# A change to a kernel

A Trainium2 kernel in Tile for eight cores. Each change is traced through the code before it is run; then its result is given, and at the end why.

## The inputs

From the reference program:

~~~python
D_MODEL = 1024
BATCH = 1
SEQ = 512
DEPTH = 2
GRID_W = 64
N_MIXERS = 2
NA_HEADS = 16
NA_HEAD_DIM = D_MODEL // NA_HEADS
NA_ROWS_MAX = 8
NA_KW = 16
NA_QB = 16
NA_KC = NA_QB + NA_KW
NEG_INF = -1e30
RW_HEAD = 64
RW_HEADS = D_MODEL // RW_HEAD
RW_DECAY_LORA = max(32, int(round(1.8 * D_MODEL ** 0.5 / 32)) * 32)
RW_ICLR_LORA = max(32, int(round(1.8 * D_MODEL ** 0.5 / 32)) * 32)
RW_GATE_LORA = max(32, int(round(0.6 * D_MODEL ** 0.8 / 32)) * 32)
RW_GN_EPS = 64e-5
D_FF = 2816
LN_EPS = 1e-5
DN_ALPHA = (2 * DEPTH) ** 0.25
DN_BETA = (8 * DEPTH) ** -0.25
kernel_name = "hybrid_natten_rwkv7_macaron_deepnorm"
_drawn_inputs = setup_float32
def setup_float32(seed: int = 0) -> dict:
    key = jax.random.key(0)
    ks = iter(jax.random.split(key, 32))
    D, F = D_MODEL, D_FF
    n_a = (DEPTH + 1) // 2
    n_b = DEPTH // 2
    nrm = lambda shape, s: jax.random.normal(next(ks), shape, jnp.float32) * s
    return {
        'x': nrm((BATCH, SEQ, D), 1.0),
        'ffn_w_in': nrm((DEPTH, 2, D, 2 * F), D ** -0.5),
        'ffn_w_out': nrm((DEPTH, 2, F, D), F ** -0.5 * DN_BETA),
        'ln_g': 1.0 + nrm((DEPTH, 3, D), 0.02),
        'ln_b': nrm((DEPTH, 3, D), 0.02),
        'na_w_qkv': nrm((n_a, D, 3 * D), D ** -0.5),
        'na_b_qkv': nrm((n_a, 3 * D), 0.02),
        'na_rpb': nrm((n_a, NA_HEADS, 2 * NA_ROWS_MAX - 1, 2 * NA_KW - 1), 0.02),
        'na_w_o': nrm((n_a, D, D), D ** -0.5 * DN_BETA),
        'na_b_o': nrm((n_a, D), 0.02),
        'rw_mix': jax.random.uniform(next(ks), (n_b, 6, D), jnp.float32),
        'rw_w_rkv': nrm((n_b, 3, D, D), D ** -0.5),
        'rw_w0': jax.random.uniform(next(ks), (n_b, 2, D), jnp.float32, -6.0, 0.0),
        'rw_w1': nrm((n_b, 2, D, RW_DECAY_LORA), D ** -0.5),
        'rw_w2': nrm((n_b, 2, RW_DECAY_LORA, D), 0.5 * RW_DECAY_LORA ** -0.5),
        'rw_a0': nrm((n_b, 2, D), 0.1),
        'rw_a1': nrm((n_b, 2, D, RW_ICLR_LORA), D ** -0.5),
        'rw_a2': nrm((n_b, 2, RW_ICLR_LORA, D), 0.5 * RW_ICLR_LORA ** -0.5),
        'rw_g1': nrm((n_b, D, RW_GATE_LORA), D ** -0.5),
        'rw_g2': nrm((n_b, RW_GATE_LORA, D), RW_GATE_LORA ** -0.5),
        'rw_k_k': 0.85 + nrm((n_b, D), 0.02),
        'rw_k_a': 1.0 + nrm((n_b, D), 0.02),
        'rw_r_k': nrm((n_b, RW_HEADS, RW_HEAD), 0.1),
        'rw_lnx_g': 1.0 + nrm((n_b, D), 0.02),
        'rw_lnx_b': nrm((n_b, D), 0.02),
        'rw_w_out': nrm((n_b, D, D), D ** -0.5 * DN_BETA),
    }
def setup_float32(seed=0):
    import zlib
    import numpy as np
    out = dict(_drawn_inputs(seed))
    spreads = {}
    factors = {'na_b_qkv': 6.971,
     'na_rpb': 33.338,
     'na_b_o': 3.519,
     'rw_w1': 8.0,
     'rw_w2': 8.0,
     'rw_a0': 7.185,
     'rw_k_k': 64.0,
     'rw_k_a': 8.0,
     'rw_lnx_g': 28.653,
     'rw_lnx_b': 27.211}
    for name, (base, spread) in spreads.items():
        noise = np.random.default_rng([zlib.crc32(name.encode()), seed]).standard_normal(out[name].shape)
        drawn = base * np.exp(spread * noise) if base else spread * noise
        out[name] = __import__('jax').numpy.asarray(drawn.astype(out[name].dtype))
    for name, factor in factors.items():
        out[name] = (out[name] * factor).astype(out[name].dtype)
    return out
def setup_inputs():
    return {k: jnp.asarray(v).astype(jnp.bfloat16) for k, v in setup_float32(0).items()}
~~~

## The kernel

This version passes the check below. Parts that the changes do not touch are left out, as marked.

~~~python
import math
from concourse import mybir
import concourse.bass as bass
BF = mybir.dt.bfloat16
F32 = mybir.dt.float32
ACT = mybir.ActivationFunctionType
ALU = mybir.AluOpType
AX = mybir.AxisListType
C8 = ("core_a", "core_b", "hbm")
G8 = [list(range(8))]
ALPHA = 4 ** 0.25
LN_EPS = 1e-5
# ... lines 13 to 32 left out
def kernel(tc, ins, outs):
# ... lines 34 to 36 left out
    with (
        tc.sbuf_pool(name="wt", bufs=1) as wp,
        tc.sbuf_pool(name="cst", bufs=1) as cp,
# ... lines 40 to 42 left out
    ):
        def bank(dt=F32, n=512):
            return pp.tile([128, n], dt, tag="ps", name="ps")
        flip = [0]
        def evac(o, i, eng=None):
            if eng is None:
                eng = "av"[flip[0] % 2]
                flip[0] += 1
            if eng == "v":
                nc.vector.tensor_copy(o, i)
            else:
                nc.scalar.copy(o, i)
# ... lines 55 to 60 left out
        def after_(i, after, why="order"):
            if after is not None:
                tc.add_manual_dep(i.ins, after.ins.name, SYNC, reason=why)
            return i
        def dma(o, i, after=None):
            return after_(nc.sync.dma_start(out=o, in_=i), after, "load order")
        wz = cp.tile([128, 512], BF, name="wz")
        nc.vector.memset(wz[:], 0.0)
        def warm(n, src=None):
            ps = bank()
            src = wz[:] if src is None else src
            for _ in range(n):
                nc.tensor.matmul(ps[:, 0:src.shape[-1]], wz[:, 0:128], src, start=True, stop=True)
        warm(6)
        ident_f = cp.tile([128, 128], F32, name="ident_f")
# ... lines 76 to 82 stand in the diff
        def load_win(l, s, after=None):
            src = ins["ffn_w_in"][l, s]
            w_in[l, s] = []
            for q in range(4):
                t = wp.tile([128, 2, 2, 352], BF, name=f"win{l}{s}{q}", tag=f"win{q}", bufs=2)
# ... lines 88 to 90 left out
        def load_wout(l, s, after=None):
            t = wp.tile([128, 3, 1024], BF, name=f"wout{l}{s}", tag="wout", bufs=2)
            dma(t[:, 0:2, :], ins["ffn_w_out"][l, s, 0:256, :].rearrange("(m p) n -> p m n", p=128), after)
            dma(t[0:96, 2, :], ins["ffn_w_out"][l, s, 256:352, :], after)
            w_out[l, s] = t
# ... lines 96 to 104 left out
        load_wout(0, 0)
# ... lines 106 to 117 left out
        rpb_row = cp.tile([1, 1008], BF, name="rpbrow")
        nc.gpsimd.memset(rpb_row[:], 0.0)
        rpb_d = nc.dram_tensor("rpb_pad", [1008], BF)
        vcr = cp.tile([9, 128], BF, name="vcr")
        def load_vcr(after):
            dma(vcr[0:2], ins["rw_w0"][0], after)
            dma(vcr[2:4], ins["rw_a0"][0], after)
            for i, nm in enumerate(["rw_k_k", "rw_k_a"]):
                dma(vcr[4 + i:5 + i], ins[nm][:, :], after)
            dma(vcr[6:7], ins["rw_r_k"].rearrange("a h n -> a (h n)"), after)
            for i, nm in enumerate(["rw_lnx_g", "rw_lnx_b"]):
                dma(vcr[7 + i:8 + i], ins[nm][:, :], after)
# ... lines 130 to 132 left out
        xo = op1.tile([128, 8, 2, 32], F32, name="xo")
        def x_half(h):
            for t in (2 * h, 2 * h + 1):
                ps = bank(BF, 1024)
                pv = ps[:].rearrange("p (j t) -> p j t", j=8)
                for j in range(8):
                    nc.tensor.transpose(pv[:, j, :], xin[t][:, j * 128:(j + 1) * 128], ident[:])
                r0 = (t % 2) * 4
                for jj in range(2):
# ... lines 142 to 148 stand in the diff
        nc.gpsimd.memset(ones_d[:], 1.0 / 1024)
        lnf = cp.tile([128, 2, 2, 3, 8], F32, name="lnf")
        mxf = cp.tile([128, 59], F32, name="mxf")
        vf = cp.tile([128, 9], F32, name="vf")
        def setup_rows():
            ps = bank(BF, 1024)
            nc.tensor.transpose(ps[:, 0:96], lnr[:], ident[0:96, 0:96])
            nc.tensor.transpose(ps[:, 128:187], mxr[:], ident[0:59, 0:59])
            nc.vector.tensor_copy(lnf[:].rearrange("p a b c j -> p (a b c j)"), ps[:, 0:96])
            nc.vector.tensor_copy(mxf[:], ps[:, 128:187])
        def setup_rows2():
            ps = bank(BF, 1024)
            nc.tensor.transpose(ps[:, 0:9], vcr[:], ident[0:9, 0:9])
            nc.vector.tensor_copy(vf[:], ps[:, 0:9])
        def rsqrt(v, shape, pool, nm):
            I32 = mybir.dt.int32
            a, b, c = 0.37518978, -1.25150762, 1.8763188
            y = pool.tile(shape, F32, name=nm + "y", tag=nm + "y")
            t = pool.tile(shape, F32, name=nm + "t", tag=nm + "t")
            nc.vector.tensor_scalar(y[:].bitcast(I32), v[:].bitcast(I32), -0.5, float(0x5F3759DF), op0=ALU.mult, op1=ALU.add)
            nc.vector.scalar_tensor_tensor(t[:], y[:], math.sqrt(a), y[:], op0=ALU.mult, op1=ALU.mult)
            nc.vector.tensor_tensor(t[:], t[:], v[:], ALU.mult)
# ... lines 171 to 186 stand in the diff
            nc.scalar.activation(zz[:, :, 1, :], z[:], ACT.Square)
            nc.vector.tensor_copy(zz[:, :, 0, :], z[:])
            return z, zz
        def ln_b(l, s, state, h, xbf):
            with tc.high_priority(offset=150):
                return ln_b_(l, s, state, h, xbf)
        def ln_b_(l, s, state, h, xbf):
            T = 32
            z, zz = state
            xr = xo[:, :, h, :]
            st = bank()
            for j in range(8):
                nc.tensor.matmul(st[:, 0:2 * T], ones_d[:], zz[:, j].rearrange("p a t -> p (a t)"), start=(j == 0), stop=(j == 7))
# ... lines 200 to 202 left out
            nc.scalar.activation(m2[:], st[:, 0:T], ACT.Square)
            nc.scalar.copy(mu[:], st[:, 0:T])
            nc.vector.scalar_tensor_tensor(v[:], m2[:], -1.0, st[:, T:2 * T], op0=ALU.mult, op1=ALU.add)
            nc.vector.tensor_scalar(v[:], v[:], 0.0, LN_EPS, op0=ALU.max, op1=ALU.add)
            gb = lnf[:, 0, l, s, :].rearrange("p (j o) -> p j o", o=1).to_broadcast([128, 8, T])
            bb = lnf[:, 1, l, s, :].rearrange("p (j o) -> p j o", o=1).to_broadcast([128, 8, T])
            nc.gpsimd.tensor_tensor(z[:], z[:], mu[:].rearrange("p (o t) -> p o t", o=1).to_broadcast([128, 8, T]), ALU.subtract)
# ... lines 210 to 212 left out
            nc.vector.tensor_tensor(t[:], z[:], rstd[:].rearrange("p (o t) -> p o t", o=1).to_broadcast([128, 8, T]), ALU.mult)
            nc.vector.tensor_tensor(xbf, t[:], bb, ALU.add)
            def update():
                b2 = lnb2[:] if (l, s) == (0, 0) else lnf[:, 1, l, s, :]
                nc.gpsimd.tensor_tensor(xr, t[:], b2.rearrange("p (j o) -> p j o", o=1).to_broadcast([128, 8, T]), ALU.add)
# ... lines 218 to 231 left out
        def fill(n, after):
            for _ in range(min(n, len(fills))):
                after_(fills.pop(0)(), after)
        marks = {}
        class Ffn:
            def __init__(self, l, s, final=None):
                self.l, self.s, self.final = l, s, final
                self.hT, self.recv, self.st, self.xs = {}, {}, {}, [None, None]
            def mm(self, ps, m, u, j, h, x):
# ... lines 241 to 243 left out
                marks.setdefault(("in", self.l, self.s, h), i)
                self.last = i
            def act(self, m, pg, pu, h):
# ... lines 247 to 250 left out
                nc.scalar.activation(th[0:fn], pg[0:fn, 0:256], ACT.Tanh, scale=0.5)
                nc.vector.scalar_tensor_tensor(th[0:fn], th[0:fn], 1.0, pg[0:fn, 0:256], op0=ALU.add, op1=ALU.mult)
                nc.vector.tensor_tensor(self.hT[h][0:fn, m, :], th[0:fn], pu[0:fn, 256:512], ALU.mult)
                if (self.l, self.s) in ((0, 1), (1, 0)):
                    fill(4, self.last)
                    if h == 1 and (m == 0 or (self.l, m) == (0, 1)):
                        for _ in range(2):
                            after_(fills_v.pop(0)(), self.last)
            def s1(self, h, x, ms=(0, 1, 2), mid=None):
                for m in ms:
                    ps = bank()
                    for u in range(2):
                        for j in range(8):
                            self.mm(ps, m, u, j, h, x)
                            if (u, j) == (1, 0) and m == ms[-1] and mid is not None:
                                after_(self.last, marks["sum", self.l, self.s, 0])
                        if u == 0 and m == ms[-1] and mid is not None:
                            mid()
                    self.act(m, ps, ps, h)
            def s1_first(self, x):
                pss = [[bank(), bank()] for m in range(3)]
# ... lines 272 to 278 left out
            def s2(self, h):
                wo, hT = w_out[self.l, self.s], self.hT[h]
                part = fp.tile([128, 8, 8, 32], BF, name="part", tag="part")
                pss = [bank() for _ in range(4)]
# ... lines 283 to 291 left out
                for jp in range(4):
                    ps = pss[jp]
                    for m in range(3):
                        mm(2 * jp + 1, m)
                    evac(part[:, :, jp * 2:jp * 2 + 2, :].rearrange("p s j t -> p j s t"),
                         ps[:].rearrange("p (j s t) -> p j s t", j=2, s=8))
                self.recv[h] = fp.tile([128, 8, 256], BF, name="recv", tag="recv")
# ... lines 299 to 312 stand in the diff
                upd = ln_b(l, 0 if s == 0 else 2, self.st[h], h, xbf[:])
                if self.final is None:
                    self.xs[h] = gather_x(h, xbf[:].rearrange("p j t -> p (j t)"))
                    upd()
                    return
                self.xs[h] = xbf
            def s4(self, h, after=None):
                xbf = self.xs[h]
                ot = self.final.tile([32, 1024], BF, name="ot", tag="ot", bufs=2)
                for q in range(2):
                    ps = bank(BF, 1024)
                    for j in range(4):
                        nc.tensor.transpose(ps[0:32, j * 128:(j + 1) * 128], xbf[:, q * 4 + j, :], ident[:])
                    evac(ot[:, q * 512:(q + 1) * 512], ps[0:32, 0:512], "va"[q])
                og = self.final.tile([32, 8, 1024], BF, name="og", tag="og", bufs=2)
                all_gather(og[:], ot[:])
# ... lines 329 to 341 stand in the diff
            x = gather_x(h, xbf[:].rearrange("p j t -> p (j t)"))
            upd()
            return x
        def own_proj(l, wmat, orv, loads=None):
            st = own_a(wmat, orv[:, 0], 0, ("own" + str(l), 0))
            if loads is not None:
                loads()
            x0 = own_b(l, st, 0)
            st1 = own_a(wmat, orv[:, 1], 1)
            warm(7, st[1][:].rearrange("p j a t -> p (j a t)"))
# ... lines 352 to 356 left out
        bqf = cp.tile([128, 3], F32, name="bqf")
        lnb2 = cp.tile([128, 8], F32, name="lnb2")
# ... lines 359 to 371 left out
        def att_masks():
# ... lines 373 to 377 left out
            nc.vector.tensor_scalar(cif[:], cif[:], -1.0, 15.0, op0=ALU.mult, op1=ALU.add)
# ... lines 379 to 384 left out
            nc.gpsimd.tensor_tensor(flip_id[:], flips[0][:], flips[1][:], ALU.add)
# ... lines 386 to 389 left out
            for n in range(4):
                qs = at1.tile([128, 1], F32, name=f"qs{n}")
                nc.vector.tensor_scalar(qs[:], cif[:], float(16 * n - 8), 0.0, op0=ALU.add, op1=ALU.max)
                nc.vector.tensor_scalar(qs[:], qs[:], 48.0, float(-KC0[n]), op0=ALU.min, op1=ALU.add)
# ... lines 394 to 398 left out
                nc.vector.tensor_tensor(msk[:, n, :], m1[:], d[:], ALU.add)
        def att_bias():
            for n in range(4):
                off = KC0[n] - 16 * n + 16
                for hf in range(2):
                    src = bass.AP(tensor=rpb_x[hf][:].tensor, offset=rpb_x[hf][:, off:off + 1].offset, ap=[list(rpb_x[hf][:].ap[0]), [31, 8], [1, 32]])
                    after_(nc.vector.tensor_tensor(bt[:, hf, n], src, msk[:, n:n + 1, :].to_broadcast([128, 8, 32]), ALU.add), marks["qkv", 0])
# ... lines 406 to 408 left out
        def att_qkv(h, x, us=(1, 2, 0)):
            if True:
                for u in us:
                    ps = bank()
                    for j in range(8):
                        i = nc.tensor.matmul(ps[:, 0:256].rearrange("p (r t) -> p r t", r=8), w_qkv[:, j, u, :], x[:, :, j, :],
                                             start=(j == 0), stop=(j == 7))
                        marks.setdefault(("qkv", h), i)
                    if u == 0:
                        for e in range(2):
                            pe = slice(e * 64, e * 64 + 64)
                            nc.scalar.activation(qbd[pe, h * 4:h * 4 + 4, e, :].rearrange("p n (r c) -> p n r c", r=4),
                                                 ps[pe, 0:256].rearrange("p (r n c) -> p n r c", r=4, n=4), ACT.Identity,
                                                 bias=bqf[pe, 0:1], scale=0.125)
                    elif u == 1:
                        nc.vector.tensor_scalar(kT[:, h * 256:(h + 1) * 256], ps[:, 0:256], bqf[:, 1:2], None, op0=ALU.add)
                    else:
                        for n in range(4):
                            src = ps[:, 0:256].rearrange("p (r c) -> p r c", r=4)[:, :, KC0[n]:KC0[n] + 32]
                            if n % 2 == 0:
                                nc.vector.tensor_scalar(vT[:, n, h], src, bqf[:, 2:3], None, op0=ALU.add)
                            else:
                                nc.scalar.activation(vT[:, n, h], src, ACT.Identity, bias=bqf[:, 2:3], scale=1.0)
        vw = at1.tile([128, 4, 2, 128], BF, name="vw")
        def att_v(kt):
            vps = bank(BF, 1024)
            for n in range(4):
                nc.tensor.transpose(vps[:, n * 128:(n + 1) * 128], vT[:, n, kt].rearrange("p r c -> p (r c)"), ident[:])
            evac(vw[:, :, kt, :], vps[:, 0:512].rearrange("p (n c) -> p n c", n=4), "v")
# ... lines 438 to 443 stand in the diff
                for nn in range(2):
                    n = np_ * 2 + nn
                    sv = sp[:, nn * 256:(nn + 1) * 256]
                    nc.tensor.matmul(sv, flip_id[:], bt[:, hf, n].rearrange("p r c -> p (r c)"), start=True, stop=False)
# ... lines 448 to 453 stand in the diff
                P = op1.tile([128, 2, 256], BF, name=f"P{t}")
                for nn in range(2):
                    nc.scalar.activation(P[:, nn], sp[:, nn * 256:(nn + 1) * 256], ACT.Exp, bias=nm[:, nn:nn + 1], scale=1.0,
# ... lines 457 to 466 stand in the diff
                P, rs = Ps[t], rss[t]
                nc.vector.reciprocal(rs[:], rs[:])
                tp = bank(BF, 1024)
                for nn in range(2):
                    nc.vector.tensor_scalar(P[:, nn], P[:, nn], rs[:, nn:nn + 1], None, op0=ALU.mult)
                    for kt in range(2):
# ... lines 473 to 479 stand in the diff
                        for e in range(2):
                            nc.tensor.matmul(opss[hf][e * 64:e * 64 + 64, n * 64:(n + 1) * 64], vw[:, n, kt, e * 64:e * 64 + 64],
                                             pT[:, nn * 2 + kt, e * 64:e * 64 + 64], start=(kt == 0), stop=(kt == 1))
                if np_ == 1:
# ... lines 484 to 498 stand in the diff
            return ps
        def mm_heads(o, lhsT, rhs, first=True):
            for e in HS:
                nc.tensor.matmul(o(e), lhsT(e), rhs(e), start=first, stop=True, skip_group_check=not first)
        zmark = [None]
        def zero_bank():
            ps = bank()
            zmark[0] = nc.tensor.matmul(ps[:], ident[:], zeros[:], start=True, stop=True, skip_group_check=True)
            return ps
        def c8(t):
            return t[:].rearrange("p (c t) -> p c t", t=64)
        def rwkv(f10, xbf_own, op1):
            pg1, pre = open_pool("rwpre", 1)
            xg = f10.xs
            ss = [fp.tile([128, 8, 8, 32], BF, name=f"ss{h}", tag="part") for h in range(2)]
            e31 = pre.tile([128, 17, 8], BF, name="e31")
            e0 = pre.tile([128, 17, 8], BF, name="e0")
            nc.gpsimd.memset(e31[:, 0, :], 0.0)
            nc.gpsimd.memset(e0[:, 16, :], 0.0)
            xxo = pre.tile([128, 2, 8, 32], BF, name="xxo")
            xso = pre.tile([128, 2, 8, 2], BF, name="xso")
            xsi = pre.tile([128, 2, 8, 30], BF, name="xsi")
# ... lines 521 to 523 left out
            def own_edges():
                for h in range(2):
                    nc.vector.tensor_tensor(xso[:, h, :, 0], xbf_own[:, h, :, 1], e31[:, bass.ds(pid + 8 * h, 1), :].rearrange("p o j -> p (o j)"), ALU.add)
                    nc.vector.tensor_tensor(xso[:, h, :, 1], xbf_own[:, h, :, 30], e0[:, bass.ds(pid + 8 * h + 1, 1), :].rearrange("p o j -> p (o j)"), ALU.add)
# ... lines 528 to 530 left out
            def shift_in(h, after=None):
                x, s = xg[h], ss[h]
                after_(nc.vector.tensor_tensor(s[:, 0:6, :, 1:31], x[:, 0:6, :, 0:30], x[:, 0:6, :, 2:32], ALU.add), after)
                nc.gpsimd.tensor_tensor(s[:, 6:8, :, 1:31], x[:, 6:8, :, 0:30], x[:, 6:8, :, 2:32], ALU.add)
                nc.vector.tensor_tensor(s[:, :, :, 0], e31[:, h * 8:h * 8 + 8, :], x[:, :, :, 1], ALU.add)
            def shift_out(h, r0, r1):
                x, s = xg[h], ss[h]
                nc.vector.tensor_tensor(s[:, r0:r1, :, 31], x[:, r0:r1, :, 30], e0[:, h * 8 + r0 + 1:h * 8 + r1 + 1, :], ALU.add)
            acc = {}
            def part(u, src, w, h, r0=0, r1=8, after=None):
                for j in range(8):
                    i = nc.tensor.matmul(acc[u][:, h * 256 + r0 * 32:h * 256 + r1 * 32].rearrange("p (r t) -> p r t", r=r1 - r0), w[:, u, j, :],
                                         src[h][:, r0:r1, j, :], start=False, stop=True, skip_group_check=True)
                    if j == 0:
                        after_(i, after)
# ... lines 546 to 549 left out
            def lora1(w, src, after=None):
                for m in range(4):
                    mn = 128 if m < 3 else 32
                    o = hp[0:mn, m * 64:(m + 1) * 64].rearrange("p (h t) -> p h t", h=2)
                    for j in range(8):
                        i = nc.tensor.matmul(o, w[:, j, m * 128:m * 128 + mn], src[:, :, j, :], start=False, stop=True, skip_group_check=True)
                        if m == 0 and j == 0:
                            after_(i, after)
# ... lines 558 to 565 left out
            part(2, xg, w_rkv, 0, after=marks["sum", 1, 0, 1])
            for u in (1, 0, 2):
                last = part(u, ss, rkv2, 0, 0, 7, after=marks["sum", 1, 0, 1])
            lora1(lw, xbf_own)
            for h in range(2):
                nc.vector.tensor_tensor(xsi[:, h], xbf_own[:, h, :, 0:30], xbf_own[:, h, :, 2:32], ALU.add)
# ... lines 572 to 575 left out
            hid = pre.tile([128, 4, 64], BF, name="hid")
            nc.gpsimd.memset(hid[:, 3, :], 0.0)
            sgt = pre.tile([128, 2, 64], F32, name="sgt")
            nc.scalar.activation(hid[:, 0, :], hp[:, 0:64], ACT.Tanh)
            nc.scalar.activation(sgt[:, 0, :], hp[:, 128:192], ACT.Tanh, scale=0.5)
            nc.scalar.activation(sgt[0:32, 1, :], hp[0:32, 192:256], ACT.Tanh, scale=0.5)
            nc.scalar.copy(hid[:, 1, :], hp[:, 64:128])
            nc.vector.tensor_scalar(hid[:, 2, :], sgt[:, 0, :], 0.5, 0.5, op0=ALU.mult, op1=ALU.add)
            nc.vector.tensor_scalar(hid[0:32, 3, :], sgt[0:32, 1, :], 0.5, 0.5, op0=ALU.mult, op1=ALU.add)
            ha = pre.tile([128, 8, 4, 2, 32], BF, name="ha")
# ... lines 586 to 594 left out
            kb = pre.tile([128, 512], BF, name="kb")
            ksq = pre.tile([128, 512], BF, name="ksq")
            nc.scalar.activation(ksq[:], acc[1][:], ACT.Square, scale=vf[:, 4:5])
            nps = bank()
            for i in range(4):
                nc.tensor.matmul(nps[:, i * 2:i * 2 + 2], ksq[:, i * 128:(i + 1) * 128], hsel[:], start=True, stop=True)
            sn = pre.tile([128, 8], F32, name="sn")
            nc.vector.tensor_scalar(sn[:], nps[:, 0:8], 1e-24, None, op0=ALU.max)
            rn8 = rsqrt(sn, [128, 8], pre, "kkn")
            lam = [pre.tile([128, 512], F32, name=f"lam{z}", tag=f"lam{z}") for z in range(2)]
            cum = [pre.tile([128, 512], F32, name=f"cum{z}") for z in range(2)]
            ta = [pre.tile([128, 512], BF, name=f"ta{z}") for z in range(2)]
            for z in range(2):
                ps = bank()
                nc.tensor.matmul(ps[:].rearrange("p (h r t) -> p h r t", h=2, r=8), w2z[:, z, :], hv[:, 0], start=True, stop=True)
                nc.scalar.activation(lam[z][:], ps[:], ACT.Tanh, bias=vh[:, z:z + 1], scale=0.5)
                (nc.vector, nc.gpsimd)[z].tensor_scalar(lam[z][:], lam[z][:], 1.0, -0.5 * DECAY_C, op0=ALU.add, op1=ALU.mult)
# ... lines 612 to 618 stand in the diff
                nc.scalar.activation(ta[z][:], ps[:], ACT.Tanh, bias=vh[:, 2 + z:3 + z], scale=0.5)
                nc.scalar.activation(ta[z][:], ta[z][:], ACT.Identity, bias=mhalf[:, 0:1], scale=-0.5)
            kkn = pre.tile([128, 512], BF, name="kkn")
            for u in (0, 2):
                if u == 2:
# ... lines 624 to 626 left out
            def tr64(src, rhs=None):
                if rhs is not None:
                    ps = bank()
                    for c in range(8):
                        mm_heads(lambda e: ps[e, c * 64:(c + 1) * 64], lambda e: src[e, c, :], lambda e: rhs[e, e])
                    return c8(ps)
                tp = bank(BF, 1024)
                for c in range(8):
                    for e in HS:
                        nc.tensor.transpose(tp[e, c * 64:(c + 1) * 64], src[e, c, :], ident[e, e])
                return tp[:, 0:512].rearrange("p (c d) -> p c d", c=8)
# ... lines 638 to 645 left out
            Ltx = [[op1.tile([128, 8, 64], BF, name=f"Lt{z}{q}") for q in range(2)] for z in range(2)]
            Xx = [[op1.tile([128, 8, 64], BF, name=f"X{z}{q}") for q in range(2)] for z in range(2)]
            Dt = op1.tile([128, 2, 8], F32, name="Dt")
            kz = [pre.tile([128, 512], BF, name=f"kz{z}") for z in range(2)]
            Ep = [pre.tile([128, 8, 66], BF, name=f"Ep{z}") for z in range(2)]
            En = [pre.tile([128, 8, 66], BF, name=f"En{z}") for z in range(2)]
            for z in range(2):
                nc.gpsimd.memset(Ep[z][:, :, 0:1], 1.0)
                nc.gpsimd.memset(En[z][:, :, 0:1], 1.0)
            lo, hi = slice(0, 64), slice(1, 65)
# ... lines 656 to 669 stand in the diff
                for c in range(8):
                    mm_heads(lambda e: ps[e, c * 64:(c + 1) * 64], lambda e: ar[z][e, c, 0, :], lambda e: bk[z][e, 0, c, :])
                nc.vector.tensor_tensor(Lx[z][0][:], c8(ps), mkl[:, z:z + 1, :].to_broadcast([128, 8, 64]), ALU.mult)
# ... lines 673 to 679 stand in the diff
                for z in range(2):
                    Lc, Lt = Lx[z][a], Ltx[z][a]
                    p1 = bank()
                    for c in range(8):
                        mm_heads(lambda e: p1[e, c * 64:(c + 1) * 64], lambda e: Lt[e, c, :], lambda e: Lc[e, c, :])
                    evac(Lx[z][b][:], c8(p1), "a")
                    if lev < 4:
                        p2 = bank()
                        for c in range(8):
                            mm_heads(lambda e: p2[e, c * 64:(c + 1) * 64], lambda e: Lc[e, c, :], lambda e: Lt[e, c, :])
                        evac(Ltx[z][b][:], c8(p2), "av"[z])
                for z in range(2):
                    p3 = bank()
                    for c in range(8):
                        mm_heads(lambda e: p3[e, c * 64:(c + 1) * 64], lambda e: Lx[z][b][e, c, :], lambda e: Xx[z][a][e, c, :])
                    nc.vector.tensor_tensor(Xx[z][b][:], c8(p3), Xx[z][a][:], ALU.add)
            rb = pre.tile([128, 512], BF, name="rb")
            nc.scalar.copy(rb[:], acc[0][:])
            vb = pre.tile([128, 512], BF, name="vb")
# ... lines 699 to 706 stand in the diff
            gps = bank()
            gv = gps[:].rearrange("p (h r t) -> p h r t", h=2, r=8)
            nc.tensor.matmul(gv, g2[:, 0, :], hv[:, 2], start=True, stop=False)
            nc.tensor.matmul(gv, g2[0:32, 1, :], hv[0:32, 3], start=False, stop=True)
            gb = pre.tile([128, 512], BF, name="gb")
            ga = op1.tile([128, 512], BF, name="ga")
            nc.scalar.copy(gb[:], gps[:])
            nc.gpsimd.tensor_scalar(ga[:], gb[:], vf[:, 7:8], None, op0=ALU.mult)
            bps = bank()
            nc.tensor.matmul(bps[:], bdrk[:], rks[:], start=True, stop=True)
            bon = pre.tile([128, 512], F32, name="bon", tag="lam0")
            gbb = op1.tile([128, 512], F32, name="gbb")
            bsb = pre.tile([128, 512], F32, name="bsb")
            nc.scalar.copy(bsb[:], bps[:])
            nc.gpsimd.tensor_tensor(bon[:], bsb[:], vb[:], ALU.mult)
            nc.gpsimd.tensor_scalar(bon[:], bon[:], vf[:, 8:9], None, op0=ALU.add)
            nc.gpsimd.tensor_tensor(gbb[:], bon[:], gb[:], ALU.mult)
            vt = op1.tile([128, 8, 64], BF, name="vt")
            evac(vt[:], tr64(c8(vb), cen), "a")
            for z in range(2):
                nc.scalar.activation(Dt[:, z, :].rearrange("p (c o) -> p c o", o=1), c8(cum[z])[:, :, 63:64], ACT.Exp)
                nc.vector.tensor_tensor(bk[z][:, 1], c8(kz[z]), b_d[z], ALU.mult)
                nc.vector.tensor_tensor(ar[z][:, :, 1, :], c8(rb), r_d[z], ALU.mult)
                for cc in range(2):
                    ps = bank()
# ... lines 732 to 734 left out
                    nc.vector.tensor_tensor(Mk[z][:, cc * 4:cc * 4 + 4].rearrange("p c a t -> p c (a t)"),
                                            ps[:].rearrange("p (c t) -> p c t", c=4),
                                            mk[:, z:z + 1].rearrange("p o a t -> p o (a t)").to_broadcast([128, 4, 128]), ALU.mult)
                evac(yx[z][:, :, 1, :], tr64(ar[z][:, :, 0, :]), "a")
                ps = bank()
                for c in range(8):
                    mm_heads(lambda e: ps[e, c * 64:(c + 1) * 64], lambda e: Mk[z][e, c, 0, :], lambda e: vt[e, c, :])
                evac(yx[z][:, :, 0, :], c8(ps), "a")
                ps = bank()
                for c in range(8):
                    mm_heads(lambda e: ps[e, c * 64:(c + 1) * 64], lambda e: bk[z][e, 0, c, :], lambda e: ar[z][e, c, 1, :])
                nc.vector.tensor_tensor(Rb[z][:], c8(ps), mk[:, z, 1:2, :].to_broadcast([128, 8, 64]), ALU.mult)
                evac(bt_[z][:], tr64(bk[z][:, 0]), "v")
                evac(kt_[z][:], tr64(bk[z][:, 1]), "a")
# ... lines 749 to 755 left out
            for z in range(2):
                zb[z] = zero_bank()
                marks.setdefault("inv", zmark[0])
                for c in range(8):
                    mm_heads(lambda e: zb[z][e, c * 64:(c + 1) * 64], lambda e: kt_[z][e, c, :], lambda e: vt[e, c, :], first=False)
            load_win(1, 1, marks["inv"])
            load_wout(1, 1, marks["inv"])
# ... lines 763 to 766 left out
            for z in range(2):
                for cc in range(2):
                    ps = bank()
# ... lines 770 to 772 left out
                    evac(gh[z][:, cc * 4:cc * 4 + 4].rearrange("p c a d -> p (c a d)"), ps[:], "av"[cc])
            for z in range(2):
                ps = bank()
                nc.tensor.matmul(ps[:].rearrange("p (c d) -> p c d", d=64), ident[:], idr[:], start=True, stop=True, skip_group_check=True)
                for c in range(8):
                    mm_heads(lambda e: ps[e, c * 64:(c + 1) * 64], lambda e: gh[z][e, c, 1, :], lambda e: bt_[z][e, c, :], first=False)
                evac(ph[z][:], c8(ps), "a")
                for c in range(8):
                    mm_heads(lambda e: zb[z][e, c * 64:(c + 1) * 64], lambda e: bt_[z][e, c, :], lambda e: gh[z][e, c, 0, :], first=False)
            for z in range(2):
                ps = bank()
                nc.tensor.matmul(ps[:].rearrange("p (c t) -> p c t", c=8), ident[:], ar[z][:, :, 1, :], start=True, stop=True, skip_group_check=True)
                for c in range(8):
                    mm_heads(lambda e: ps[e, c * 64:(c + 1) * 64], lambda e: gh[z][e, c, 1, :], lambda e: Rb[z][e, c, :], first=False)
                evac(qT[z][:], ps[:], "a")
# ... lines 788 to 803 left out
            orv = op1.tile([128, 2, 8, 32], BF, name="orv2")
            y2 = inv.tile([128, 512], BF, name="y2")
            st = bank()
            for h in range(2):
                nc.scalar.activation(y2[:, h * 256:(h + 1) * 256], yp[:, h * 256:(h + 1) * 256], ACT.Square)
                for i in (2 * h, 2 * h + 1):
                    nc.tensor.matmul(st[:, i * 2:i * 2 + 2], y2[:, i * 128:(i + 1) * 128], hsel64[:], start=True, stop=True)
            warm(4, y2[:])
            v = inv.tile([128, 8], F32, name="gv")
            nc.vector.tensor_scalar(v[:], st[:, 0:8], GN_EPS, None, op0=ALU.add)
            rr = rsqrt(v, [128, 8], inv, "gn")
            yg = inv.tile([128, 512], F32, name="yg")
            rs_c = to_channels(rr[:], inv, "grs", 4)
            for h in range(2):
                sl = slice(h * 256, (h + 1) * 256)
                after_(nc.vector.tensor_tensor(yg[:, sl], yp[:, sl], ga[:, sl], ALU.mult), marks["grs"])
            ob = inv.tile([128, 2, 8, 32], BF, name="ob2")
            for h in range(2):
                sl = slice(h * 256, (h + 1) * 256)
                nc.vector.tensor_tensor(yg[:, sl], yg[:, sl], rs_c[:, sl], ALU.mult)
                nc.vector.tensor_tensor(ob[:, h].rearrange("p s t -> p (s t)"), yg[:, sl], gbb[:, sl], ALU.add)
                all_to_all(orv[:, h], ob[:, h])
            close_pool(ig2)
            close_pool(ig1)
            return own_proj(1, rw_wo, orv)
# ... lines 829 to 835 left out
        rwp = wp
        w_rkv = rwp.tile([128, 3, 8, 128], BF, name="wrkv")
        lw = rwp.tile([128, 8, 416], BF, name="lw")
        rkv2 = rwp.tile([128, 3, 8, 128], BF, name="wrkv2")
        lw2 = rwp.tile([128, 8, 416], BF, name="lw2")
        w2z = rwp.tile([128, 2, 128], BF, name="w2z")
# ... lines 842 to 849 stand in the diff
                dma(lw[:, :, z * 64:z * 64 + 64], ins["rw_w1"][0, z].rearrange("(j p) n -> p j n", p=128), after)
                dma(lw[:, :, 128 + z * 64:128 + z * 64 + 64], ins["rw_a1"][0, z].rearrange("(j p) n -> p j n", p=128), after)
            dma(lw[:, :, 256:416], ins["rw_g1"][0].rearrange("(j p) n -> p j n", p=128), after)
            for z in range(2):
                dma(w2z[z * 64:z * 64 + 64, z, :], ins["rw_w2"][0, z], after)
# ... lines 855 to 857 left out
        def mix_w(w, w2, mi, mix):
            def scale(j):
                return lambda: nc.scalar.activation(w2[:, j], w[:, j], ACT.Identity, scale=mix[:, mi * 8 + j:mi * 8 + j + 1])
            return [scale(j) for j in range(8)]
        def less_w(u, j):
            return lambda: nc.vector.scalar_tensor_tensor(w_rkv[:, u, j:j + 4], rkv2[:, u, j:j + 4], -2.0, w_rkv[:, u, j:j + 4], op0=ALU.mult, op1=ALU.add)
# ... lines 864 to 868 left out
        hself = rwp.tile([128, 2], F32, name="hself")
        hsel = rwp.tile([128, 2], BF, name="hsel")
        hsel64 = rwp.tile([128, 2], BF, name="hsel64")
        vh = rwp.tile([128, 4], F32, name="vh")
        ka = rwp.tile([128, 2], F32, name="ka")
        bdf = rwp.tile([128, 128], F32, name="bdf")
        bd1 = rwp.tile([128, 128], BF, name="bd1")
        bd64 = rwp.tile([128, 128], BF, name="bd64")
        bdrk = rwp.tile([128, 128], BF, name="bdrk")
        mk = rwp.tile([128, 2, 2, 64], BF, name="mk")
# ... lines 879 to 886 stand in the diff
        zeros = rwp.tile([128, 512], BF, name="zeros")
        def rwkv_consts():
            nc.gpsimd.memset(w2z[:], 0.0)
            nc.gpsimd.memset(a2z[:], 0.0)
            nc.gpsimd.memset(hself[:], 0.0)
# ... lines 892 to 895 left out
            nc.gpsimd.tensor_scalar(vh[:], vf[:, 0:4], 0.5, None, op0=ALU.mult)
            nc.gpsimd.tensor_scalar(ka[:, 0:1], vf[:, 5:6], -1.0, None, op0=ALU.mult)
            nc.gpsimd.tensor_scalar(ka[:, 1:2], vf[:, 5:6], -1.0, 1.0, op0=ALU.mult, op1=ALU.add)
# ... lines 899 to 903 left out
            nc.gpsimd.tensor_scalar(bdrk[:], bdf[:], vf[:, 6:7], None, op0=ALU.mult)
            mf = rwp.tile([128, 128], BF, name="mf")
            for z in range(2):
                sg = 1 if z == 0 else -1
                for q in range(3):
# ... lines 909 to 912 left out
                        nc.gpsimd.affine_select(mf[:], bd1[:], pattern=[[-sg, 128]], compare_op=ALU.is_ge, fill=0.0,
                                                base=-1, channel_multiplier=sg)
                    for e in HS:
                        nc.gpsimd.tensor_copy(mk[e, z, q, :] if q < 2 else mkl[e, z, :], mf[e, e])
            for e in HS:
# ... lines 918 to 928 stand in the diff
        def setup_b():
            nc.gpsimd.tensor_copy(bqf[:], mxf[:, 56:59])
            nc.gpsimd.tensor_scalar(mixh[:], mxf[:, 0:48], 0.5, None, op0=ALU.mult)
            nc.gpsimd.tensor_scalar(bqf[:, 0:1], bqf[:, 0:1], 0.125, None, op0=ALU.mult)
            nc.gpsimd.tensor_scalar(lnb2[:], mxf[:, 48:56], 1.0 / ALPHA, None, op0=ALU.mult)
            nc.gpsimd.tensor_tensor(lnb2[:], lnb2[:], lnf[:, 1, 0, 0, :], ALU.add)
# ... lines 935 to 943 left out
        load_win(0, 1, marks["sum", 0, 0, 0])
        f.s3b(0)
        f.s2(1)
        att_qkv(0, f.xs[0], (1,))
        f.s3a(1)
        att_qkv(0, f.xs[0], (2,))
        f.s3b(1)
# ... lines 951 to 964 stand in the diff
        close_pool(attg1)
        close_pool(xin_pool)
        own = wp.tile([128, 2, 8, 32], BF, name="ownbf")
        f = Ffn(0, 1)
        f.s1(0, xs[0])
        load_wout(1, 0, marks["in", 0, 1, 0])
# ... lines 971 to 975 left out
        load_lora(marks["sum", 0, 1, 0])
# ... lines 977 to 987 left out
        rwo(0, marks["in", 1, 0, 0])
# ... lines 989 to 991 left out
        rwo(1, marks["sum", 1, 0, 0])
# ... lines 993 to 1002 left out
        f.s1(1, xs[1], (2,))
        f.s3b(0)
        f.s2(1)
        warm(12, f.hT[1][:, 0:2, :].rearrange("p m t -> p (m t)"))
# ... lines 1007 to 1013 stand in the diff
~~~

## The check

Each version is built for the chip and then run in the instruction-level simulator with its race detector on. The run must end, and the outputs must be finite and agree with the reference within bounds. A version can fail by a data race, a semaphore race, a deadlock, NaN or inf, wrong values, a read of memory that it has not written, or a refusal by the build. The simulator fills memory that was never written with NaN and refuses most reads of bytes that still belong to an earlier tile. Tile gives a tile its slot at its first write; tiles of one tag take their slots in the order in which the code first writes them, while other ready work may be reordered; a deadlock over slots is found when the kernel is built.

## Change 1, to the kernel above

~~~diff
--- before.py
+++ after.py
@@ -76,7 +76,6 @@
         nc.gpsimd.memset(ident_f[:], 1.0)
         nc.gpsimd.affine_select(ident_f[:], ident_f[:], pattern=[[-1, 128]], compare_op=ALU.is_equal,
                                 fill=0.0, base=0, channel_multiplier=1)
-        ident_a = cp.tile([128, 128], F32, name="ident_a")
         ident = cp.tile([128, 128], BF, name="ident")
         nc.gpsimd.tensor_copy(ident[:], ident_f[:])
         w_in, w_out = {}, {}
@@ -142,7 +141,6 @@
                     evac(xg[h][:, r0:r0 + 4, jj * 4:jj * 4 + 4, :].rearrange("p r j t -> p j r t"),
                          ps[:].rearrange("p (j r t) -> p j r t", j=8, r=4)[:, jj * 4:jj * 4 + 4])
             nc.gpsimd.tensor_copy(xo[:, :, h, :], xg[h][:, bass.ds(pid, 1), :, :].rearrange("p o j t -> p (o j) t"))
-        nc.gpsimd.tensor_scalar(ident_a[:], ident_f[:], ALPHA, None, op0=ALU.mult)
         i025 = cp.tile([128, 128], BF, name="i025")
         nc.gpsimd.tensor_scalar(i025[:], ident_f[:], 0.25, None, op0=ALU.mult)
         ones_d = cp.tile([128, 128], BF, name="ones_d")
@@ -171,16 +169,7 @@
             nc.vector.scalar_tensor_tensor(t[:], t[:], b / math.sqrt(a), t[:], op0=ALU.add, op1=ALU.mult)
             nc.vector.scalar_tensor_tensor(y[:], t[:], c, y[:], op0=ALU.add, op1=ALU.mult)
             return y
-        def residual(zps, h):
-            nc.tensor.matmul(zps.rearrange("p (j t) -> p j t", j=8), ident_a[:], xo[:, :, h, :], start=True, stop=True, skip_group_check=True)
-        def ln_a(zps, h, res=False):
-            if res:
-                z = ap.tile([128, 8, 32], F32, name="lnz", tag="lnz")
-                zz = ap.tile([128, 8, 2, 32], BF, name="lnzz", tag="lnzz")
-                nc.scalar.activation(zz[:, :, 1, :], zps, ACT.Square)
-                nc.vector.tensor_copy(zz[:, :, 0, :], zps)
-                nc.scalar.copy(z[:], zps)
-                return z, zz
+        def ln_a(zps, h):
             z = ap.tile([128, 8, 32], F32, name="lnz", tag="lnz")
             nc.vector.scalar_tensor_tensor(z[:], xo[:, :, h, :], ALPHA, zps, op0=ALU.mult, op1=ALU.add)
             zz = ap.tile([128, 8, 2, 32], BF, name="lnzz", tag="lnzz")
@@ -299,14 +288,10 @@
                 all_to_all(self.recv[h][:], part[:].rearrange("p s j t -> p s (j t)"))
             def s3a(self, h):
                 zp = bank()
-                res = h == 1 and (self.l, self.s) != (0, 1)
-                if res:
-                    residual(zp[:, 0:256], h)
                 for r in range(8):
-                    i = nc.tensor.matmul(zp[:, 0:256], i025[:], self.recv[h][:, r, :], start=(r == 0 and not res), stop=(r == 7),
-                                         skip_group_check=res)
+                    i = nc.tensor.matmul(zp[:, 0:256], i025[:], self.recv[h][:, r, :], start=(r == 0), stop=(r == 7))
                     marks.setdefault(("sum", self.l, self.s, h), i)
-                self.st[h] = ln_a(zp[:, 0:256].rearrange("p (j t) -> p j t", j=8), h, res)
+                self.st[h] = ln_a(zp[:, 0:256].rearrange("p (j t) -> p j t", j=8), h)
             def s3b(self, h):
                 l, s = self.l, self.s
                 xbf = fp.tile([128, 8, 32], BF, name="xbf", tag="xbf") if (l, s) != (1, 0) else own[:, h]
@@ -329,13 +314,12 @@
                 dma(out[0, h * 256:(h + 1) * 256, :].rearrange("(r t) d -> t r d", r=8), og[:], after)
         def own_a(wmat, orv, h, mark=None):
             zp = bank()
-            residual(zp[:, 0:256], h)
             for j in range(8):
                 for r in range(8):
                     i = nc.tensor.matmul(zp[:, j * 32:(j + 1) * 32], wmat[:, r, j * 128:(j + 1) * 128], orv[:, r, :],
-                                         start=False, stop=(r == 7), skip_group_check=True)
+                                         start=(r == 0), stop=(r == 7))
                     marks.setdefault(mark, i)
-            return ln_a(zp[:, 0:256].rearrange("p (j t) -> p j t", j=8), h, True)
+            return ln_a(zp[:, 0:256].rearrange("p (j t) -> p j t", j=8), h)
         def own_b(l, st, h):
             xbf = fp.tile([128, 8, 32], BF, name="xbf", tag="xbf")
             upd = ln_b(l, 1, st, h, xbf[:])
@@ -438,6 +422,8 @@
         def att_core(op1, ap):
             k4 = kT[:].rearrange("p (r c) -> p r c", c=64)
             sps, Ps, rss = [], [], []
+            orv = op1.tile([128, 2, 8, 32], BF, name="orv")
+            opss = []
             for t in range(4):
                 hf, np_ = t // 2, t % 2
                 sp = bank()
@@ -448,6 +434,8 @@
                     nc.tensor.matmul(sv.rearrange("p (r c) -> p r c", c=32), qbd[:, hf * 4 + n].rearrange("p e q -> p (e q)"),
                                      k4[:, :, KC0[n]:KC0[n] + 32], start=False, stop=True)
                 sps.append(sp)
+            def soft(t):
+                sp = sps[t]
                 nm = op1.tile([128, 2], F32, name=f"nm{t}")
                 nc.vector.tensor_reduce(nm[:], sp[:].rearrange("p (n k) -> p n k", n=2), axis=AX.X, op=ALU.max, negate=True)
                 rs = op1.tile([128, 2], F32, name=f"rs{t}")
@@ -457,10 +445,7 @@
                                          accum_out=rs[:, nn:nn + 1])
                 Ps.append(P)
                 rss.append(rs)
-            att_v(1)
-            orv = op1.tile([128, 2, 8, 32], BF, name="orv")
-            opss = []
-            for t in range(4):
+            def values(t):
                 hf, np_ = t // 2, t % 2
                 if np_ == 0:
                     opss.append(bank())
@@ -473,7 +458,7 @@
                         i = nn * 2 + kt
                         nc.tensor.transpose(tp[:, i * 128:(i + 1) * 128], P[:, nn, kt * 128:(kt + 1) * 128], ident[:])
                 pT = op1.tile([128, 4, 128], BF, name=f"pT{t}")
-                evac(pT[:], tp[:, 0:512].rearrange("p (i q) -> p i q", i=4), "vvaa"[t])
+                evac(pT[:], tp[:, 0:512].rearrange("p (i q) -> p i q", i=4), "vvva"[t])
                 for nn in range(2):
                     n = np_ * 2 + nn
                     for kt in range(2):
@@ -484,15 +469,20 @@
                     ob = ap.tile([128, 256], BF, name="ob", tag="ob")
                     evac(ob[:].rearrange("p (r n c) -> p n r c", r=4, n=4), opss[hf][:, 0:256].rearrange("p (n r c) -> p n r c", n=4, r=4), "v")
                     all_to_all(orv[:, hf], ob[:].rearrange("p (s t) -> p s t", s=8))
+            soft(0)
+            soft(1)
+            att_v(1)
+            values(0)
+            values(1)
+            soft(2)
+            soft(3)
+            values(2)
+            values(3)
             return orv
         HS = (slice(0, 64), slice(64, 128))
-        def to_channels(tok, pool, nm, n, scale=None):
+        def to_channels(tok, pool, nm, n):
             w = pool.tile([128, n, 2, 64], BF, name=nm + "w", tag=nm + "w")
-            b = tok.rearrange("p (i h o) -> p i h o", h=2, o=1).to_broadcast([128, n, 2, 64])
-            if scale is None:
-                marks[nm] = nc.vector.tensor_copy(w[:], b)
-            else:
-                marks[nm] = nc.vector.tensor_tensor(w[:], b, scale[:].rearrange("p (o h c) -> p o h c", o=1, h=2).to_broadcast([128, n, 2, 64]), ALU.mult)
+            marks[nm] = nc.vector.tensor_copy(w[:], tok.rearrange("p (i h o) -> p i h o", h=2, o=1).to_broadcast([128, n, 2, 64]))
             ps = bank()
             for i in range(n):
                 nc.tensor.matmul(ps[:, i * 128:(i + 1) * 128], w[:, i].rearrange("p h c -> p (h c)"), ident[:], start=True, stop=True)
@@ -612,7 +602,7 @@
                 if z == 0:
                     nc.scalar.copy(kb[:], acc[1][:])
             nc.vector.tensor_tensor_scan(cum[0][:], cmask[:].rearrange("p c t -> p (c t)"), lam[0][:], 0.0, op0=ALU.mult, op1=ALU.add)
-            rn = to_channels(rn8[:], pre, "rn", 4, nkr)
+            rn = to_channels(rn8[:], pre, "rn", 4)
             for z in range(2):
                 ps = bank()
                 l2 = nc.tensor.matmul(ps[:].rearrange("p (h r t) -> p h r t", h=2, r=8), a2z[:, z, :], hv[:, 1], start=True, stop=True)
@@ -656,14 +646,14 @@
             a_d = [Ep[0][:, :, lo], En[1][:, :, hi]]
             r_d = [Ep[0][:, :, hi], En[1][:, :, lo]]
             b_d = [En[0][:, :, hi], Ep[1][:, :, lo]]
-            nc.vector.tensor_tensor(kkn[:], rn[:], kb[:], ALU.mult)
+            nc.vector.scalar_tensor_tensor(kkn[:], rn[:], nkk[:, 0:1], kb[:], op0=ALU.mult, op1=ALU.mult)
             for z in range(2):
                 if z == 1:
                     nc.vector.tensor_tensor_scan(cum[1][:], cmask[:].rearrange("p c t -> p (c t)"), lam[1][:], 0.0, op0=ALU.mult, op1=ALU.add)
                 for t, sgn in ((Ep[z], 1.0), (En[z], -1.0)) if z == 0 else ((En[z], -1.0), (Ep[z], 1.0)):
                     nc.scalar.activation(t[:, :, 1:65], c8(cum[z]), ACT.Exp, scale=sgn)
                 ba = pre.tile([128, 512], BF, name=f"ba{z}")
-                nc.vector.tensor_tensor(ba[:], ta[z][:], kkn[:], ALU.mult)
+                (nc.vector, nc.gpsimd)[z].tensor_tensor(ba[:], ta[z][:], kkn[:], ALU.mult)
                 nc.vector.tensor_tensor(ar[z][:, :, 0, :], c8(kkn), a_d[z], ALU.mult)
                 nc.vector.tensor_tensor(bk[z][:, 0], c8(ba), b_d[z], ALU.mult)
                 ps = bank()
@@ -673,7 +663,7 @@
                 ps = bank()
                 for c in range(8):
                     mm_heads(lambda e: ps[e, c * 64:(c + 1) * 64], lambda e: bk[z][e, 0, c, :], lambda e: ar[z][e, c, 0, :])
-                nc.vector.tensor_tensor(Ltx[z][0][:], c8(ps), mk[:, z, 0:1, :].to_broadcast([128, 8, 64]), ALU.mult)
+                lt1 = nc.vector.tensor_tensor(Ltx[z][0][:], c8(ps), mk[:, z, 0:1, :].to_broadcast([128, 8, 64]), ALU.mult)
                 nc.gpsimd.tensor_tensor(Xx[z][0][:], Ltx[z][0][:], idc[:].rearrange("p (o t) -> p o t", o=1).to_broadcast([128, 8, 64]), ALU.add)
             for lev in range(5):
                 a, b = lev % 2, (lev + 1) % 2
@@ -699,8 +689,8 @@
             nc.scalar.copy(vb[:], acc[2][:])
             for z in range(2):
                 fz = pre.tile([128, 512], BF, name=f"fz{z}")
-                nc.vector.tensor_scalar(fz[:], ta[z][:], ka[:, 0:1], ka[:, 1:2], op0=ALU.mult, op1=ALU.add)
-                nc.vector.tensor_tensor(kz[z][:], fz[:], kb[:], ALU.mult)
+                nc.gpsimd.tensor_scalar(fz[:], ta[z][:], ka[:, 0:1], ka[:, 1:2], op0=ALU.mult, op1=ALU.add)
+                after_(nc.vector.tensor_tensor(kz[z][:], fz[:], kb[:], ALU.mult), lt1)
             rks = pre.tile([128, 512], BF, name="rks")
             nc.gpsimd.tensor_tensor(rks[:], kz[0][:], kz[1][:], ALU.add)
             nc.gpsimd.tensor_tensor(rks[:], rks[:], rb[:], ALU.mult)
@@ -842,8 +832,8 @@
         a2z = rwp.tile([128, 2, 128], BF, name="a2z")
         g2 = rwp.tile([128, 2, 128], BF, name="g2")
         mixh = rwp.tile([128, 48], F32, name="mixh")
-        def load_rkv(after):
-            for u in (1, 0, 2):
+        def load_rkv(after, us):
+            for u in us:
                 dma(w_rkv[:, u], ins["rw_w_rkv"][0, u].rearrange("(j p) n -> p j n", p=128), after)
         def load_lora(after):
             for z in range(2):
@@ -879,8 +869,7 @@
         mkl = rwp.tile([128, 2, 64], BF, name="mkl")
         idc = rwp.tile([128, 64], BF, name="idc")
         idr = rwp.tile([128, 8, 64], BF, name="idr")
-        nkb = rwp.tile([128, 128], BF, name="nkb")
-        nkr = rwp.tile([128, 128], F32, name="nkr")
+        nkk = rwp.tile([128, 1], F32, name="nkk")
         mhalf = rwp.tile([128, 1], F32, name="mhalf")
         cen = rwp.tile([128, 128], BF, name="cen")
         cmask = rwp.tile([128, 8, 64], BF, name="cmask")
@@ -918,11 +907,8 @@
                 nc.gpsimd.tensor_copy(idc[e, :], ident[e, e])
             nc.gpsimd.tensor_copy(idr[:], idc[:].rearrange("p (o t) -> p o t", o=1).to_broadcast([128, 8, 64]))
             nc.gpsimd.tensor_tensor(cen[:], ident[:], bd64[:], ALU.subtract)
-            nc.gpsimd.tensor_scalar(nkb[:], ones_d[:], vf[:, 4:5], -1024.0, op0=ALU.mult, op1=ALU.mult)
             nc.gpsimd.memset(mhalf[:], -0.5)
-            ps = bank()
-            nc.tensor.matmul(ps[:, 0:128], nkb[:], ident[:], start=True, stop=True)
-            nc.vector.tensor_copy(nkr[:], ps[:, 0:128])
+            nc.gpsimd.tensor_scalar(nkk[:], vf[:, 4:5], -1.0, None, op0=ALU.mult)
             nc.gpsimd.memset(cmask[:], 1.0)
             nc.gpsimd.memset(cmask[:, :, 0:1], 0.0)
             nc.gpsimd.memset(zeros[:], 0.0)
@@ -951,14 +937,15 @@
         att_bias()
         att_qkv(0, f.xs[0], (0,))
         warm(34, kT[:, 0:256])
-        load_wout(0, 1, marks["qkv", 0])
-        load_rkv(marks["sum", 0, 0, 1])
+        load_wout(0, 1, marks["sum", 0, 0, 1])
+        load_rkv(marks["sum", 0, 0, 1], (1,))
         att_v(0)
         att_qkv(1, f.xs[1], (1, 0, 2))
         w_o = wp.tile([128, 8, 1024], BF, name="w_o", tag="wo", bufs=1)
         for q in range(2):
             dma(w_o[:, q * 4:q * 4 + 4], ins["na_w_o"][0, q * 512:(q + 1) * 512].rearrange("(r p) n -> p r n", p=128), marks["qkv", 1])
         load_vcr(marks["qkv", 1])
+        load_rkv(marks["qkv", 1], (0, 2))
         orv = att_core(at1, at2)
         xs = own_proj(0, w_o, orv, lambda: load_win(1, 0, marks["own0", 0]))
         close_pool(attg2)
@@ -1007,7 +994,7 @@
         f.s3a(1)
         f.s4(0, marks["sum", 1, 1, 1])
         f.s3b(1)
-        warm(14, f.st[1][1][:].rearrange("p j a t -> p (j a t)"))
+        warm(8, f.st[1][1][:].rearrange("p j a t -> p (j a t)"))
         f.s4(1)
         close_pool(fg)
         close_pool(fpg)
~~~

### Trace

1. The hunks, in order.
 - `ident_a` (F32 [128,128], pool `cp`) and its scaling by ALPHA go.
 - `residual` and the `res` branch of `ln_a` go; every residual now takes the `scalar_tensor_tensor` on `xo` and PSUM.
 - `s3a`: the sum over `recv` starts its own group at r=0. `own_a`: each j starts its own group at r=0.
 - `att_core`: one loop writes four score banks; `soft(t)` and `values(t)` become functions, called 0,1, `att_v(1)`, values 0,1, soft 2,3, values 2,3. `pT2` is evacuated on Vector.
 - `to_channels` loses `scale`. `nkb`/`nkr` are replaced by `nkk` [128,1], applied in `kkn`.
 - `ba1` moves to GpSimd, `fz` moves to GpSimd, and `kz` gets a manual edge to `lt1`.
 - `load_rkv` takes `us`; `load_wout(0,1)` and the rkv loads of u = 0 and 2 get other marks.
 - The last `warm` goes from 14 to 8.

2. `s3a`. `zp[:, 0:256]` gets eight matmuls: r=0 `start=True`, r=1..6 neither flag, r=7 `stop=True`. No other group is opened in that bank. The sum is 0.25·Σ recv, and `ln_a` gives z = ALPHA·xo + sum. The removed form put ALPHA·xo into the bank through `ident_a`, so the value is the same. `marks["sum", ...]` is still set by `setdefault` at the r=0 matmul, so every user of the mark finds it.

3. `own_a`. Could a start flag in one bank destroy a neighbouring column group? For j=0, columns 0:32 run r=0 (start) to r=7 (stop). j=1 then starts at columns 32:64, and so on to j=7 at 224:256. The Trainium skill's PSUM page says the start flag clears the written-bits of the whole bank over the written quadrants but leaves the data, and that matmuls complete in program order. When j=1 clears the bits, group 0 has had its eighth matmul and never adds again. Two groups are never open together because r is the inner loop. The previous `start=False` relied on the bits set by `residual`; that need goes with it. The data of all eight groups stand when `ln_a` reads.

4. `ln_a` operands. `z` is F32 [128,8,32], `xo[:, :, h, :]` is F32 [128,8,32] in SBUF, and `zps` is the [128,8,32] view of PSUM. That is one PSUM tensor input, which VectorE allows. `zz[:, :, 1, :]` is Square of z and `zz[:, :, 0, :]` its copy, the same contents as the removed branch gave. Does the update of `xo` overtake this read? `own_a(h=0)` reads `xo` half 0 before `own_b(h=0)` calls `upd()`, and `s3a` precedes `s3b` for each half. Reads and writes of `xo` are tracked accesses in the right code order, so z has the old residual. No printed use of `ident_a` or `residual` survives.

5. `att_core`, names and order. The score loop leaves `sps` = [sp0..sp3]. `soft(0)`, `soft(1)` append P0,P1 and rs0,rs1; `values(0)` has hf=0, np_=0, appends `opss[0]`, and reads `Ps[0]`. `values(1)` has np_=1, adds no bank, uses columns n=2,3 of `opss[0]`, then evacuates to `ob` and calls `all_to_all(orv[:, 0], ...)`. `soft(2)`, `soft(3)` make the list four long before `values(2)`, which appends `opss[1]`; `values(3)` uses it. `orv` is now created before `values` needs it. `soft` uses only t, sp and its own loop variable; `values` keeps its own `hf, np_`. Names `nm{t}`, `rs{t}`, `P{t}`, `pT{t}` are unchanged, and all four P were live together before too.

6. `att_core`, banks. First writes in tag order: sp0, sp1, sp2, sp3, the `att_v(1)` bank, then tp0 (transposes precede the value matmuls), opss0, tp1, tp2, opss1, tp3. Is there a cycle of slots? sp0 and sp1 are released by `soft(0)` and `soft(1)`, which need no new bank. The largest sum if nothing but sp0 and sp1 were freed is sp2, sp3, vps, tp0, opss0, tp1: six. `s1_first` takes six banks of the same tag at once. sp2 and sp3 are freed by `soft(2)`, `soft(3)`, which likewise take no bank, so none of sp0 to sp3 waits for a later tile.

7. `att_v(1)` reads `vT[:, n, 1]`, written by `att_qkv(1, ..., (1, 0, 2))` before. `values(0)` needs `vw[:, n, 0]` and `vw[:, n, 1]`; `att_v(0)` and `att_v(1)` both come earlier in code. The new `"vvva"[t]` gives "v" for t=2, which reads PSUM from VectorE: legal.

8. `to_channels`. Both printed calls pass four arguments: `(rn8[:], pre, "rn", 4)` and `(rr[:], inv, "grs", 4)`. w[token, i, h, c] is now rn; the matmul with `ident` puts it at channel partition, token column. It returns `ps`. Before, w carried rn·nkr, with nkr[token, c] = −k_k[c], since `nkb` was 1/1024·vf4·(−1024) transposed. Now `kkn` = (rn·nkk)·kb with nkk[c] = −vf[c,4], still −k_k·k/|k_k·k|. The rounding to bf16 falls on rn rather than on the product: an error of the same relative size.

9. The new `scalar_tensor_tensor` takes `rn` (PSUM F32 [128,512]), `nkk[:, 0:1]` (SBUF F32 pointer) and `kb` (SBUF BF). One tensor is in PSUM, and the output is SBUF. All start at partition 0. `nkk` is written in `rwkv_consts` beside `vh` and `ka`, which read `vf` too, and it takes the place of the `nkr` write there. `kb` is written by `nc.scalar.copy(kb[:], acc[1][:])` earlier. The removed matmul and evacuation take their bank with them.

10. GpSimd operands. `ba1` = ta[1]·kkn: all three are SBUF bf16 tiles of `pre`, none in PSUM. `fz` reads `ta[z]` and the F32 scalars of `ka` from SBUF; the two scalars share a dtype. Its reader, the Vector multiply with `kb`, is a tracked cross-engine dependency.

11. `lt1`. Inside the z loop it is rebound; after the loop it is the z=1 `Ltx` multiply. Does it depend on `kz`? Its chain is ps ← bk[1][:,0] and ar[1][..0..] ← ba1, kkn, Ep, En. None reads `kz` or `fz`. The edge points to an earlier instruction, so there is no cycle. `rks` on GpSimd waits for `kz`, thus for `lt1`, thus for `ba1` on GpSimd; `ba1` is earlier in code and `rks` is not ready until it has run, so a ready-only ordering cannot put `rks` ahead. The edge is Vector to Vector, as with `marks["grs"]`, where the mark is a Vector copy and the dependant a Vector multiply.

12. Loads. `marks["sum", 0, 0, 1]` comes from `f.s3a(1)`, traced before `load_wout(0, 1, ...)`. `marks["qkv", 1]` comes from `att_qkv(1, ...)`, before `load_rkv(..., (0, 2))`. Over the two calls u = 1, 0, 2 are all loaded, once each. `wout` has `bufs=2`; (0,0) and (0,1) take the two slots. The fills that read `w_rkv` are traced in `act` of Ffn (0,1), after both calls, so they wait for the DMAs. Neither awaited matmul needs those weights: the first needs `recv`, the second `x` and `w_qkv`.

13. Space falls: `ident_a`, `nkb` and `nkr` leave, and `nkk` takes one 4-byte column. `warm(8, ...)` streams 8·2·32 = 512 columns, within one bank, and only burns time.

14. Weighing. No fault was met. The riskiest new accesses are the per-j start flags in one bank, closed by `start=(r == 0), stop=(r == 7)` with r innermost, and the PSUM read of `rn` with `nkk`, closed by the `nkk` write in `rwkv_consts` and the single PSUM input. What remains is left-out code, such as another use of a removed name. The forecast is a pass.

Verdict before the run: it passes the check (chance of passing: 92 in 100).

### Result

The version passed the check.

## Why change 1 passed

A near version read memory that it had not written, or went out of bounds:

~~~text
concourse.bass_interp.WorkerFailure: Worker process crashed during simulation: 1 (exit code 1), 2 (exit code 1), 3 (exit code 1), 4 (exit code 1), 5 (exit code 1), 6 (exit code 1), 7 (exit code 1), 8 (exit code 1)
Worker 1 raised RuntimeError: Attempt to read data for sbuf tensor vw_195 (id: 38) accessed memory that's uninitialized
(The other workers' errors are in this exception's `raised`, and on stderr.)
~~~

From that version to this one:

~~~diff
--- before.py
+++ after.py
@@ -472,6 +472,6 @@
             soft(0)
             soft(1)
+            att_v(1)
             values(0)
-            att_v(1)
             values(1)
             soft(2)
~~~

Change 1 splits attention into `soft(t)` and `values(t)` and sets `att_v(1)` by hand between them. That position is where it could most easily have broken. `values(0)` does not stay in half 0 of the keys: for each `nn` it runs `kt in range(2)` and reads `vw[:, n, kt, e * 64:e * 64 + 64]`, so n=0 and n=1 are read at kt=0 and at kt=1. The kt=1 half is written only by the `evac(vw[:, :, kt, :], ...)` of `att_v(1)`; `att_v(0)` filled kt=0 earlier. In this version `att_v(1)` stands before `values(0)`, so all of `vw` is written first.

The near version differs by that one line, placed after `values(0)`. Its message names the tile: "Attempt to read data for sbuf tensor vw_195 (id: 38) accessed memory that's uninitialized". The message names no instruction, but in the printed code the kt=1 matmuls of `values(0)` are the only reads of that half that then stand before its write. The rule comes from the code and the message: a dependency follows the order in which the code writes the accesses, so a read traced before its only writer waits for nothing and finds unwritten bytes. The `own_a` start flags hold because r is the inner loop and each group ends at `stop=(r == 7)`.

On a chip. No chip run of this version is shown, and a pass in the simulator leaves that open.

The trace in hindsight. The forecast was right. Step 7 decided it: `values(0)` needs both halves of `vw`, and "`att_v(0)` and `att_v(1)` both come earlier in code". Step 14 nevertheless named the `own_a` flags and `nkk` as the riskiest accesses; the near version shows the `att_v(1)` position was fragile.

Step 5 is false in "`soft` uses only t, sp and its own loop variable": it also uses `sps`, `op1`, `Ps` and `rss`. Its conclusion stands, because `soft(0)` and `soft(1)` fill the lists before `values(0)` indexes them.

Step 6's support from `s1_first` and step 12's account of the fills rest partly on left-out lines. Step 12 also places the fills only in `act` of Ffn (0,1), while the printed condition is `(self.l, self.s) in ((0, 1), (1, 0))`; its conclusion stands, because both come after the two `load_rkv` calls. The pass settles, for the simulator, the bank order, the load order and the `lt1` edge. No second fault was named.

To carry over. When a loop is split into functions and a producer call is placed by hand among them, list every index the first consumer reads, such as both `kt` halves of `vw`, and check that each is written earlier in the code.
